# A change to a kernel

A Trainium2 kernel in raw Bass. Each change is traced through the code before it is run; then its result is given, and at the end why.

## The inputs

From the reference program:

~~~python
D_MODEL = 1024
BATCH = 1
SEQ = 512
DEPTH = 1
D_MIX = D_MODEL
N_MIXERS = 4
GROUP_W = D_MIX // N_MIXERS
HEAD_DIM = 64
N_HEADS_G = GROUP_W // HEAD_DIM
SSD_STATE = 128
SSD_CONV = 4
SSD_CHUNK = 128
RWKV_DECAY_LORA = 32
RWKV_A_LORA = 32
RWKV_GATE_LORA = 64
RWKV_GN_EPS = 64e-5
GLA_DK = GROUP_W // 2
GLA_HEAD_K = GLA_DK // N_HEADS_G
GLA_GATE_LORA = 16
GLA_GATE_TAU = 16.0
GLA_CHUNK = 64
MLSTM_CONV = 4
MLSTM_CHUNK = 64
N_EXPERTS = 32
TOP_K = 4
D_EXPERT = D_MODEL
SWIGLU_LIMIT = 7.0
SWIGLU_ALPHA = 1.702
EXPERT_BLOCK = 128
PLE_DIM = 256
DEEPNORM_ALPHA = (2 * DEPTH) ** 0.25
DEEPNORM_BETA = (8 * DEPTH) ** -0.25
LN_EPS = 1e-5
NORM_EPS = 1e-5
SSD_SPLITS = (GROUP_W, GROUP_W, SSD_STATE, SSD_STATE, N_HEADS_G)
RWKV_SPLITS = (GROUP_W, GROUP_W, GROUP_W, RWKV_DECAY_LORA, RWKV_A_LORA, RWKV_GATE_LORA)
GLA_SPLITS = (GLA_DK, GLA_DK, GROUP_W, GLA_GATE_LORA, GROUP_W)
MLSTM_SPLITS = (GROUP_W, GROUP_W, GROUP_W, N_HEADS_G, N_HEADS_G, GROUP_W)
DEPTH_2 = 2
def setup_inputs(seed=0):
    out = dict(first_inputs(seed))
    for name, value in second_inputs(seed + 1).items():
        if name != "x":
            out[name + "_2"] = value
    return out
def setup_inputs(seed=0):
    import zlib
    import numpy as np
    out = dict(_drawn_inputs(seed))
    spreads = {}
    factors = {'mlstm_i_b': 8.0,
     'da_lambda_2': 3.295,
     'da_norm_g_2': 21.443,
     'hg_lb_fwd_2': 8.0,
     'hg_lb_bwd_2': 8.0,
     'hg_norm_g_2': 29.585,
     'conv_b_2': 6.618,
     'mem_2': 3.163,
     'w_mem_kv_2': 3.192}
    for name, (base, spread) in spreads.items():
        noise = np.random.default_rng([zlib.crc32(name.encode()), seed]).standard_normal(out[name].shape)
        drawn = base * np.exp(spread * noise) if base else spread * noise
        out[name] = __import__('jax').numpy.asarray(drawn.astype(out[name].dtype))
    for name, factor in factors.items():
        out[name] = (out[name] * factor).astype(out[name].dtype)
    return out
~~~

## The kernel

This version passes the check below. Parts that the changes do not touch are left out, as marked.

~~~python
from contextlib import ExitStack, contextmanager
import numpy as np
import concourse.bass as bass
from concourse import mybir
F32 = mybir.dt.float32
I32 = mybir.dt.int32
F32R = mybir.dt.float32r
ALU = mybir.AluOpType
ACT = mybir.ActivationFunctionType
AX = mybir.AxisListType
P = 128
S = 512
NT = S // P
D = 1024
# ... lines 15 to 17 left out
FF = 2816
FT = FF // P
# ... lines 20 to 46 left out
def constants():
# ... lines 48 to 59 left out
    quad = (s // 4 == t // 4) & (s <= t)
# ... lines 61 to 138 left out
def stage(nc, *names):
    with ExitStack() as ctx:
        sems = [ctx.enter_context(nc.semaphore(n)) for n in names]
# ... lines 142 to 146 left out
def lasting(nc, *names):
    with ExitStack() as ctx:
        sems = [ctx.enter_context(nc.semaphore(n)) for n in names]
# ... lines 150 to 164 left out
class Kit:
    def __init__(self, nc, const, cols):
        self.nc, self.const, self.cols, self.first, self.mu, self.made = nc, const, cols, None, None, 0
        self.spare, self.last_square, self.ahead = None, None, None
    def sb(self, ctx, name, shape, dtype=F32):
        self.made += 1
        return ctx.enter_context(self.nc.sbuf_tensor(f"{name}_{self.made}", shape, dtype))
# ... lines 172 to 179 left out
    def keep_busy(self, out, *widths):
        for n in widths:
            self.nc.tensor.matmul(out[:, 0:n], self.c("ident"), self.c("fwd", P, 0, n), start=True, stop=True)
# ... lines 183 to 194 left out
def split(K, x, high, low):
    nc = K.nc
    with stage(nc, "high_ready", "low_ready") as (block, high_ready, low_ready):
        @block.scalar
        def _(act):
            for k in range(x.shape[1]):
                nc.scalar.activation(high[:, k, :], x[:, k, :], ACT.Copy).then_inc(high_ready, 1)
        @block.vector
        def _(dve):
            for k in range(x.shape[1]):
                dve.wait_ge(high_ready, k + 1)
                nc.vector.tensor_tensor(low[:, k, :], x[:, k, :], high[:, k, :], ALU.subtract).then_inc(low_ready, 1)
def project(K, w, n_tiles, kt, high, low, n, out, residual=None, alpha=1.0, ring=4):
# ... lines 208 to 210 left out
    with ExitStack() as ctx:
        raw = K.sb(ctx, "w_raw", [P, ring, kt * P])
# ... lines 213 to 215 left out
        with stage(nc, *[f"loaded{r}" for r in range(ring)], "high_ready", "low_ready", "product", "taken") as (block, *sems):
            loaded, (high_ready, low_ready, product, taken) = sems[:ring], sems[ring:]
            @block.sync
            def _(sp):
                for r in range(ring):
                    sp.dma_start(raw[:, r, :], w[r]).then_inc(loaded[r], 16)
                if rounds > 1:
                    with sp.Fori(1, rounds) as i:
                        for r in range(ring):
                            sp.wait_ge(low_ready, (i - 1) * ring + (r + 1))
                            sp.dma_start(raw[:, r, :], w[bass.ds(i * ring + r, 1), :, :].rearrange("a p k -> (a p) k")).then_inc(loaded[r], 16)
            @block.scalar
            def _(act):
                def round_of(i, first):
                    for r in range(ring):
# ... lines 231 to 233 left out
                        nc.scalar.activation(wh[:, r, :], raw[:, r, :], ACT.Copy).then_inc(high_ready, 1)
# ... lines 235 to 239 left out
            def _(dve):
# ... lines 241 to 249 left out
                def round_of(i, first):
                    for r in range(ring):
                        dve.wait_ge(high_ready, i * ring + (r + 1))
                        nc.vector.tensor_tensor(wl[:, r, :], raw[:, r, :], wh[:, r, :], ALU.subtract).then_inc(low_ready, 1)
# ... lines 254 to 263 left out
            def _(pe):
                def round_of(i, first):
                    for r in range(ring):
                        pe.wait_ge(high_ready, i * ring + (r + 1))
# ... lines 268 to 273 left out
                        pe.wait_ge(low_ready, i * ring + (r + 1))
# ... lines 275 to 283 left out
def parts_of(K, x, n=S):
# ... lines 285 to 294 left out
        self.K, self.x, self.m, self.mu, self.var, self.sq = K, x, m, mu, var, sq
# ... lines 296 to 305 left out
        self.K.nc.tensor.matmul(self.mu, weight, total, start=True, stop=True).then_inc(self.shift, 1)
# ... lines 307 to 327 left out
def quarter_sums(K, out, sq, weight=None, stop=False):
# ... lines 329 to 332 left out
class Norm:
    def __init__(self, K, x, gain, bias, mu, spare, sq, root, sems, idle, high=None, low=None):
        self.idle = idle
        self.K, self.x, self.gain, self.bias, self.mu, self.spare, self.sq = K, x, gain, bias, mu, spare, sq
        self.root, self.high, self.low = root, high, low
        (self.mean_ready, self.centred, self.squared, self.var_ready, self.root_ready, self.inverse, self.spread,
         self.scaled, self.biased, self.high_ready, self.low_ready) = sems
# ... lines 340 to 350 left out
    def pe_means(self, pe):
        for j in range(DT):
            mm = self.mean_part(j)
        mm.then_inc(self.mean_ready, 1)
    def pe(self, pe, between=None):
        nc, K = self.K.nc, self.K
        nc.tensor.matmul(self.spare[:, 0:P], K.c("ones"), K.c("zeros"), start=True, stop=False)
        K.keep_busy(self.idle, 384)
        for j in range(DT):
            K.keep_busy(self.idle, 192)
# ... lines 361 to 366 left out
            between()
        K.keep_busy(self.idle, 384, 384)
        self.pe_spread(pe)
# ... lines 370 to 376 stand in the diff
        self.pe_spread(pe)
        self.K.keep_busy(self.idle, 384, 384)
    def pe_quarter_mean(self, pe):
        self.K.keep_busy(self.idle, 512)
        pe.wait_ge(self.mean_ready, 1)
# ... lines 382 to 384 left out
        mm.then_inc(self.mean_ready, 1)
    def act_quarter_mean(self, act):
        self.K.nc.scalar.activation(self.root, self.mu[:, 0:P], ACT.Copy).then_inc(self.mean_ready, 1)
    def pe_spread(self, pe):
        nc, K = self.K.nc, self.K
# ... lines 390 to 404 left out
    def act_results(self, act):
        nc = self.K.nc
        for j in range(DT):
# ... lines 408 to 410 left out
            else:
                nc.scalar.activation(self.high[:, j, :], self.x[:, j, :], ACT.Identity, bias=self.bias(j)).then_inc(self.high_ready, 1)
    def act_bias(self, act, j):
        act.wait_ge(self.low_ready, j + 1)
        self.K.nc.scalar.activation(self.x[:, j, :], self.x[:, j, :], ACT.Identity, bias=self.bias(j)).then_inc(self.biased, 1)
    def dve(self, dve, mean_made):
        nc, K, x = self.K.nc, self.K, self.x
        dve.wait_ge(self.mean_ready, 2 if mean_made else 1)
# ... lines 419 to 424 left out
    def act_early(self, act, offset):
        self.K.nc.scalar.activation(offset, self.mu, ACT.Square).then_inc(self.mean_ready, 1)
        self.act_root(act)
    def dve_early(self, dve):
# ... lines 429 to 441 stand in the diff
        dve.wait_ge(self.spread, 1)
        def low_part(j):
            dve.wait_ge(self.high_ready, j + 1)
# ... lines 445 to 451 stand in the diff
            if self.high is not None and j >= 2:
                low_part(j - 2)
        if self.high is not None:
            low_part(DT - 2)
            low_part(DT - 1)
def last_norm(K, x, gain, bias, out):
    nc = K.nc
    with ExitStack() as ctx:
        sq = K.sb(ctx, "sq", [P, DT, S])
        root = K.sb(ctx, "root", [P, P])
        idle = K.ps(ctx, "idle", [P, S])
        with stage(nc, *NORM_SEMS, "stored") as (block, *sems):
            norm = Norm(K, x, gain, bias, K.mu[:, :], K.spare[:, :], lambda j: sq[:, j, :], root[:, :], sems[:-1], idle[:, :])
# ... lines 465 to 510 left out
class MemoryTiles:
    def __init__(self, K, a, mem, raw, wh, wl, out):
        self.nc, self.a, self.mem, self.raw, self.wh, self.wl, self.out = K.nc, a, mem, raw, wh, wl, out
        self.high, self.low, self.count = K.mem_parts[:, 0, :, :], K.mem_parts[:, 1, :, :], 2 * MEM_TILES
    def signals(self, sems):
        self.mem_in, self.split_h, self.split_l = sems[0:3]
        self.loaded, (self.w_high, self.w_low, self.product, self.taken), self.stored = sems[3:5], sems[5:9], sems[9:11]
    def sync_mem(self, sp):
        sp.dma_start(self.mem, self.a["mem_2"]).then_inc(self.mem_in, 16)
    def sync_load(self, sp, t):
        if t >= 2:
            sp.wait_ge(self.w_low, t - 1)
        sp.dma_start(self.raw[t % 2][:, :], self.a["w_mem_kv_2"][t // MEM_TILES][t % MEM_TILES]).then_inc(self.loaded[t % 2], 16)
# ... lines 524 to 546 left out
    def scalar_mem(self, act):
        act.wait_ge(self.mem_in, 16)
        self.nc.scalar.activation(self.high, self.mem, ACT.Copy).then_inc(self.split_h, 1)
    def scalar_high(self, act, t):
# ... lines 551 to 553 left out
        self.nc.scalar.activation(self.wh[t % 2][:, :], self.raw[t % 2][:, :], ACT.Copy).then_inc(self.w_high, 1)
# ... lines 555 to 564 left out
    def vector_low(self, dve, t):
# ... lines 566 to 568 left out
        self.nc.vector.tensor_tensor(self.wl[t % 2][:, :], self.raw[t % 2][:, :], self.wh[t % 2][:, :], ALU.subtract).then_inc(self.w_low, 1)
# ... lines 570 to 1151 left out
def opening(K, a, x, y, U, lora, gate_up, g, bonus, e):
# ... lines 1153 to 1161 left out
    with ExitStack() as c1:
        high = K.sb(c1, "x_high", [P, DT, S], F32R)
        low = K.sb(c1, "x_low", [P, DT, S], F32R)
        raw = K.sb(c1, "w_raw", [P, 2, D])
# ... lines 1166 to 1191 left out
        py, pz, pzt = ([G[:, 2 * f + i, :].rearrange("p (g t) -> p g t", t=64) for i in range(2)] for f in range(3))
# ... lines 1193 to 1215 left out
        with stage(nc, *names) as (block, *sems):
# ... lines 1217 to 1224 left out
            def _(sp):
                sp.dma_start(x[:, 0:4, :], a["x"][:, 0:4, :]).then_inc(x_in0, 16)
                sp.dma_start(raw[:, 0, :], a["w_in"][IN_ORDER[0]]).then_inc(loaded[0], 16)
                sp.dma_start(x[:, 4:8, :], a["x"][:, 4:8, :]).then_inc(x_in1, 16)
                sp.dma_start(raw[:, 1, :], a["w_in"][IN_ORDER[1]]).then_inc(loaded[1], 16)
# ... lines 1230 to 1233 left out
                for n in range(2, U_TILES):
# ... lines 1235 to 1237 left out
                    sp.wait_ge(low_ready, n - 1)
                    sp.dma_start(raw[:, n % 2, :], a["w_in"][IN_ORDER[n]]).then_inc(loaded[n % 2], 16)
                sp.wait_ge(const_in, 64)
            @block.tensor
            def _(pe):
                def tile(n, half=None):
                    o = W[:, n % 2, :]
                    ks = range(DT) if half is None else range(4 * half, 4 * half + 4)
                    if not half:
                        pe.wait_ge(high_ready, n + 1)
# ... lines 1248 to 1255 left out
                    if not half:
                        pe.wait_ge(low_ready, n + 1)
# ... lines 1258 to 1447 left out
            def _(act):
# ... lines 1449 to 1452 left out
                def high_part(n):
                    act.wait_ge(loaded[n % 2], 16 * (n // 2) + 16)
                    if n >= 2:
                        act.wait_ge(product, n - 1)
                    nc.scalar.activation(wh[:, n % 2, :], raw[:, n % 2, :], ACT.Copy).then_inc(high_ready, 1)
# ... lines 1458 to 1567 left out
            def _(dve):
# ... lines 1569 to 1572 left out
                def low_part(n):
                    dve.wait_ge(high_ready, n + 1)
                    nc.vector.tensor_tensor(wl[:, n % 2, :], raw[:, n % 2, :], wh[:, n % 2, :], ALU.subtract).then_inc(low_ready, 1)
# ... lines 1576 to 1792 left out
def arrival(K, a, x, y, gates, kept, saved, gain, bias):
    nc = K.nc
    with ExitStack() as ctx:
        high = K.sb(ctx, "y_high", [P, DT, S], F32R)
        low = K.sb(ctx, "y_low", [P, DT, S], F32R)
        raw = K.sb(ctx, "w_raw", [P, 3, D])
# ... lines 1799 to 1829 left out
        with stage(nc, *names, *NORM_SEMS) as (block, *sems):
# ... lines 1831 to 1840 left out
            def _(sp):
                def weights(n):
                    if n >= 3:
                        sp.wait_ge(w_split_l, n - 2)
                    sp.dma_start(raw[:, n % 3, :], a["w_out"][n]).then_inc(loaded[n % 3], 16)
# ... lines 1846 to 1870 left out
            def _(pe):
# ... lines 1872 to 1901 left out
                norm.mean_part(DT - 1).then_inc(norm.mean_ready, 1)
# ... lines 1903 to 1924 left out
            def _(act):
                def high_part(n):
                    act.wait_ge(loaded[n % 3], 16 * (n // 3) + 16)
                    if n >= 2:
                        act.wait_ge(product, n - 1)
                    nc.scalar.activation(wh[:, n % 2, :], raw[:, n % 3, :], ACT.Copy).then_inc(w_split_h, 1)
# ... lines 1931 to 1947 left out
            def _(dve):
                step = Own(dve, own)
                def low_part(n):
# ... lines 1951 to 1954 left out
                    nc.vector.tensor_tensor(wl[:, n % 2, :], raw[:, n % 3, :], wh[:, n % 2, :], ALU.subtract).then_inc(w_split_l, 1)
                for k in range(DT):
                    dve.wait_ge(y_split_h, k + 1)
                    nc.vector.tensor_tensor(low[:, k, :], y[:, k, :], high[:, k, :], ALU.subtract).then_inc(y_split_l, 1)
                    if k == 1:
                        dve.wait_ge(loaded[0], 16)
                        nc.vector.tensor_copy(wh[:, 0, :], raw[:, 0, :]).then_inc(first_split_h, 1)
# ... lines 1962 to 2001 left out
CW = 2048
SLOTS = P
AHEAD = 2
HELD, RAW = 6, 8
# ... lines 2006 to 2008 left out
PAIRS = 6
FEW, WIDE = 2 * PAIRS, EXPERTS - 2 * PAIRS
UNITS = WIDE + PAIRS
# ... lines 2012 to 2031 left out
def mixture(K, a, x, place_y, gates, kept, saved, gain, shift):
# ... lines 2033 to 2035 left out
    with ExitStack() as ctx:
# ... lines 2037 to 2059 left out
        with ExitStack() as held:
# ... lines 2061 to 2079 left out
            raw = K.sb(held, "raw", [P, HELD, CW])
# ... lines 2081 to 2095 left out
        before = y[:, 0, P:2 * P - EXPERTS].rearrange("p (j e) -> p j e", j=NT - 1)
# ... lines 2097 to 2101 left out
        late = sg[:, 0:P].rearrange("p (j e) -> p j e", j=NT)
        with stage(nc, *[f"loaded{r}" for r in range(RAW)], *[f"more_loaded{r}" for r in range(2 * PARTS)], "pair_gates", "first_mask", "first_placed", "first_high", "picked", "rank_made", "ranks_ready", "order_made", "order_ready", "back_made", "back_ready", "late_mixed", "mask_ready", "placed", "few_ready", "number_ready", "g_high", "copied", "gates_turned",
# ... lines 2104 to 2135 left out
            def _(sp):
# ... lines 2137 to 2173 left out
                sp.wait_ge(used, (UNITS - 1) * CHUNKS + 8)
                for n in range(3):
                    ple.sync_gate(sp, n)
                sp.wait_ge(scattered, (UNITS + PAIRS) * 16)
# ... lines 2178 to 2181 left out
            def _(pool):
# ... lines 2183 to 2238 left out
                pool.wait_ge(scattered, (UNITS + PAIRS) * 16)
# ... lines 2240 to 2392 left out
            def _(act):
                def high_part(n, m):
                    piece, arrived, count = slot_of(n, m)
                    act.wait_ge(arrived, count)
                    if m >= PARTS:
                        act.wait_ge(used, n.at * CHUNKS + (m - PARTS + 1))
                    elif n.behind:
                        act.wait_ge(used, n.at * CHUNKS + ((5, 6, 11, 12)[m] - CHUNKS))
                    elif not n.first:
                        act.wait_ge(used, n.at * CHUNKS + (m - PARTS + 1))
                    nc.scalar.activation(wh[:, m % PARTS, :], piece, ACT.Copy).then_inc(w_high, 1)
# ... lines 2404 to 2474 left out
            def _(dve):
# ... lines 2476 to 2611 left out
                nc.vector.tensor_tensor(late, place, room.unsqueeze(1).to_broadcast([P, NT, EXPERTS]), ALU.is_ge).then_inc(late_ready, 1)
                dve.wait_ge(late_ready, 1)
                nc.vector.tensor_tensor(late, late, ranked, ALU.mult).then_inc(late_ready, 1)
# ... lines 2615 to 2637 left out
                dve.wait_ge(used, UNITS * CHUNKS)
# ... lines 2639 to 2641 left out
class RestOfExperts:
    def __init__(self, K, ctx, sems, over, over_ready, x_in, w, bias, late, out, pu, pd):
        self.nc, self.over, self.over_ready, self.x_in, self.w, self.bias, self.late, self.out, self.pd = K.nc, over, over_ready, x_in, w, bias, late, out, pd
        self.pg, self.pv = pu[:, 0:2, :], pu[:, 2:4, :]
        (self.ones_ready, self.x_loaded, self.loaded, self.up, self.clipped, self.sigmoid, self.value, self.glu, self.down, self.added) = sems
# ... lines 2647 to 2661 left out
    def sync(self, sp, used):
        with self.some(sp):
            sp.wait_ge(used, UNITS * CHUNKS)
            sp.dma_start(self.x[:, :, :], self.x_in).then_inc(self.x_loaded, 16)
            with sp.Fori(0, EXPERTS) as e:
                sp.wait_ge(self.added, e * DT + 2)
                sp.dma_start(self.gate[:, :], self.late[bass.ds(e, 1), :].to_broadcast([P, S])).then_inc(self.loaded, 16)
# ... lines 2669 to 2675 left out
    def tensor(self, pe, y_ready):
        nc, wt = self.nc, self.wt
        with self.some(pe):
            pe.wait_ge(y_ready, UNITS * 2)
# ... lines 2680 to 2712 left out
    def vector(self, dve, used):
        nc, gt, vl, value = self.nc, self.gt, self.vl, self.value
        with self.some(dve):
            dve.wait_ge(used, UNITS * CHUNKS)
# ... lines 2717 to 2742 left out
class Embedding:
    def __init__(self, K, ctx, sems, a, x, gain, bias, acc, bank, mu, spare):
        self.K, self.nc, self.a, self.x, self.acc, self.bank = K, K.nc, a, x, acc, bank
# ... lines 2746 to 2762 left out
        self.y_in, self.loaded = sems[:NT], sems[NT:NT + 3]
# ... lines 2764 to 2771 left out
    def sync_gate(self, sp, n):
        if n >= 3:
            sp.wait_ge(self.w_split_l, n - 2)
        sp.dma_start(self.raw[:, n % 3, :], self.a["ple_gate_w"][n]).then_inc(self.loaded[n % 3], 16)
# ... lines 2776 to 2778 left out
    def tensor(self, pe):
        K, nc, x, norm, acc, bank = self.K, self.nc, self.x, self.norm, self.acc, self.bank
# ... lines 2781 to 2828 left out
        norm.mean_part(DT - 1).then_inc(norm.mean_ready, 1)
# ... lines 2830 to 2841 left out
    def scalar(self, act):
        nc, acc, norm = self.nc, self.acc, self.norm
        def high_part(n):
            act.wait_ge(self.loaded[n % 3], 16 * (n // 3) + 16)
            if n >= 2:
                act.wait_ge(self.product, n - 1)
            nc.scalar.activation(self.wh[:, n % 2, :], self.raw[:, n % 3, :], ACT.Copy).then_inc(self.w_split_h, 1)
# ... lines 2849 to 2871 left out
    def vector(self, dve):
        nc, x, high, low, g = self.nc, self.x, self.high, self.low, self.g
        def low_part(n):
            dve.wait_ge(self.w_split_h, n + 1)
            nc.vector.tensor_tensor(self.wl[:, n % 2, :], self.raw[:, n % 3, :], self.wh[:, n % 2, :], ALU.subtract).then_inc(self.w_split_l, 1)
# ... lines 2877 to 2898 left out
def first_block(K, a, x, outer):
    nc = K.nc
    with ExitStack() as ctx:
# ... lines 2902 to 2904 left out
        with ExitStack() as c2:
# ... lines 2906 to 2913 left out
            U = K.sb(c2, "U", [P, U_TILES, S])
            K.first = K.sb(c2, "first", [P, FIRST_W])
            gate_up = K.sb(c2, "gate_up", [P, P])
            lora = K.sb(c2, "lora", [P, 256])
            g = K.sb(c2, "g", [P, 2, S])
            bonus = K.sb(c2, "bonus", [P, 2, S])
            e = K.sb(c2, "gla_decay", [P, 2, S])
# ... lines 2921 to 2925 left out
            arrival(K, a, x, y, gates, kept, saved, lambda t: K.col("ln1_g", t), lambda t: K.col("ln1_b", t))
            K.mu = K.ps(outer, "x_mu", [P, S])
            mixture(K, a, x, y, gates, kept, saved, lambda t: K.col("ln2_g", t), lambda t: K.col("ln2_b", t))
# ... lines 2929 to 2934 stand in the diff
QUADS = ["hff", "hfb", "hq", "sums", "z0", "z1", "z2", "att", "vt", "hout", "dq", "dk", "dv"]
TILE_AT = [16, 17, 18, 19, 12, 13, 14, 15, 24, 25, 26, 27, 20, 21, 22, 23] + list(range(12)) + [32, 33, 34, 28, 29, 30, 31, 35]
NTILE = 36
T_FF, T_Q, T_I, T_FB, T_DQ, T_DK, T_DV, T_MX, T_G = 0, 4, 8, 12, 16, 20, 24, 28, 31
OUT_UNITS = [(t, f) for f in (0, 1) for t in range(4)] + [(t, f) for t in range(4, 8) for f in (0, 1)]
def mixers(K, a, layer, x, cs, sn, gain, bias):
    nc = K.nc
    lam_init = 0.8 - 0.6 * float(np.exp(-0.3 * layer))
    share = 1.0 - lam_init
    with ExitStack() as ctx:
        with ExitStack() as c0:
            high = K.sb(c0, "x_high", [P, DT, S], F32R)
            low = K.sb(c0, "x_low", [P, DT, S], F32R)
            raw = K.sb(c0, "w_raw", [P, 3, D])
            wh = K.sb(c0, "w_high", [P, FIRST_TILES, D], F32R)
            wl = K.sb(c0, "w_low", [P, 2, D], F32R)
        with ExitStack() as c1:
# ... lines 2952 to 2956 left out
            quad = {}
            late = {}
            for name in QUADS:
                with ExitStack() as c2:
                    if name == "dq":
                        late["da_parts"] = K.sb(c2, "da_parts", [P, 2, H, S], F32R)
                    if name == "sums":
# ... lines 2964 to 2969 stand in the diff
            ends = K.sb(c1, "ends", [P, H, NT])
            lb = K.sb(c1, "lb", [P, 3, 2, H])
            eps = K.sb(c1, "eps", [P, 2])
# ... lines 2973 to 2983 left out
            kk = [quad["hff"], quad["hfb"]]
            q, b, att, vt, hout = quad["hq"], quad["sums"], quad["att"], quad["vt"], quad["hout"]
            z = [quad["z0"], quad["z1"], quad["z2"]]
            dq, dk, dv = quad["dq"], quad["dk"], quad["dv"]
            dvt, hgate, mx, dout = quad["hff"], quad["hfb"], quad["hq"], quad["sums"]
            prob, mem_kv, mout = quad["z0"], quad["vt"], quad["z1"]
            hsq, hsd, dsq = quad["z1"], quad["z2"][:, 0, :], quad["z2"][:, 0:2, :]
            dsd = quad["z2"][:, 2, :].rearrange("p (h t) -> p h t", t=P)
            xsq = [quad["z0"], quad["z1"]]
            dparts = late["da_parts"]
# ... lines 2994 to 3001 stand in the diff
            mvt = attt[:, 1024:2048].rearrange("p (t c) -> p t c", t=2)
            kv_k = mem_kv[:, 0:2, :].rearrange("p a (h m) -> p (a h) m", m=MEM)
            kv_v = mem_kv[:, 2:4, :].rearrange("p a (h m) -> p (a h) m", m=MEM)
# ... lines 3005 to 3018 left out
            def unit_width(n):
                return D if n < NTILE else 6 * P
            def raw_of(n):
                return ahead[n][0] if n < given else raw[:, n % 3, 0:unit_width(n)]
            def high_of(n):
                return ahead[n][1] if n < given else wh[:, n % 3, 0:unit_width(n)]
# ... lines 3025 to 3037 left out
            names = ["loaded0", "loaded1", "loaded2", "mem_in", "high_ready", "low_ready", "product", "taken", "lam_prod", "lam_sum",
# ... lines 3039 to 3046 left out
            with stage(nc, *names) as (block, *sems):
                (loaded0, loaded1, loaded2, mem_in, high_ready, low_ready, product, taken, lam_prod, lam_sum,
# ... lines 3049 to 3059 left out
                x_low = norm.low_ready
# ... lines 3061 to 3064 left out
                def _(sp):
                    if given:
                        sp.dma_start(raw[:, 0, :], a["w_in_2"][layer][TILE_AT[3]]).then_inc(loaded[0], 16)
                        sp.dma_start(raw[:, 1, :], a["w_in_2"][layer][TILE_AT[4]]).then_inc(loaded[1], 16)
                        sp.dma_start(raw[:, 2, :], a["w_in_2"][layer][TILE_AT[5]]).then_inc(loaded[2], 16)
                    for n in range(2 * given, NTILE + len(OUT_UNITS)):
                        if n >= 3:
                            sp.wait_ge(low_ready, n - 2)
                        if n >= NTILE:
                            t, f = OUT_UNITS[n - NTILE]
                            src = a["w_out_2"][layer][t][:, f * 6 * P:(f + 1) * 6 * P]
                        else:
                            src = a["w_in_2"][layer][TILE_AT[n]]
                        sp.dma_start(raw[:, n % 3, 0:unit_width(n)], src).then_inc(loaded[n % 3], 16)
                        if n == 1 and layer == 0:
                            sp.dma_start(pos[:, :], a["positions_2"].to_broadcast([P, S])).then_inc(positions_in, 16)
# ... lines 3081 to 3089 stand in the diff
                    if given:
                        pool.wait_ge(low_ready, given)
                    nc.gpsimd.memset(att[:, :, :], 0.0).then_inc(cleared, 1)
                    pool.wait_ge(chunk_done, 4)
                    nc.gpsimd.memset(att[:, :, :], 0.0).then_inc(cleared, 1)
                @block.tensor
                def _(pe):
                    def room_for(n):
                        if n >= 31:
                            pe.wait_ge(taken, n)
                        elif n >= 2:
                            pe.wait_ge(taken, n - 1)
                    def tile(n, half=None):
                        o = bank_of(n)
                        ks = range(DT) if half is None else range(4 * half, 4 * half + 4)
                        if not half:
                            pe.wait_ge(high_ready, n + 1 - given)
# ... lines 3107 to 3111 left out
                        if not half:
                            pe.wait_ge(low_ready, n + 1)
# ... lines 3114 to 3118 left out
                    def first_tiles():
                        for k in range(DT):
                            c = slice(k * P, (k + 1) * P)
                            pe.wait_ge(norm.high_ready, k + 1)
                            for n in range(FIRST_TILES):
                                if k == 0 and n >= given:
                                    pe.wait_ge(high_ready, n + 1)
# ... lines 3126 to 3129 left out
                        for n in range(FIRST_TILES):
                            pe.wait_ge(low_ready, n + 1)
# ... lines 3132 to 3285 left out
                    def turn_mem(t):
# ... lines 3287 to 3289 left out
                        else:
                            pe.wait_ge(mem_in, 16)
# ... lines 3292 to 3297 left out
                    def d_means(heads):
                        pe.wait_ge(d_squared, heads[-1] + 1)
                        if heads[0] == 0:
                            pe.wait_ge(taken, NTILE)
# ... lines 3302 to 3313 left out
                    def out_unit(i, between=None):
# ... lines 3315 to 3317 left out
                        pe.wait_ge(high_ready, n + 1 - given)
# ... lines 3319 to 3335 left out
                        pe.wait_ge(low_ready, n + 1)
# ... lines 3337 to 3340 left out
                    def mem_scores(n):
                        h, j = steps[n]
                        if j == 0:
                            pe.wait_ge(taken, (30, 30, 31, NTILE)[h])
                        if n == 0:
                            pe.wait_ge(mem_in, 16)
# ... lines 3347 to 3465 left out
                    for i in range(4, len(OUT_UNITS)):
                        if i == len(OUT_UNITS) - 3:
                            early.pe_shift(pe, dv[:, 0, :])
                        out_unit(i, squares if i == len(OUT_UNITS) - 1 else None)
                    early.pe_offset(pe, 7)
                @block.scalar
                def _(act):
                    def high_part(n):
                        act.wait_ge(loaded[n % 3], 16 * ((n - given) // 3) + 16)
                        if n >= 3:
                            act.wait_ge(product, n - 2)
                        nc.scalar.activation(high_of(n), raw_of(n), ACT.Copy).then_inc(high_ready, 1)
                    def next_part(u):
                        n = NTILE + len(OUT_UNITS) + u
                        act.wait_ge(loaded[n % 3], 16 * ((n - given) // 3) + 16)
                        nc.scalar.activation(next_high[u], next_raw[u], ACT.Copy)
                    def take(n):
                        act.wait_ge(product, n + 1)
                        func = ACT.Sigmoid if n < T_Q else ACT.Copy
                        scale = 0.125 if T_DQ <= n < T_DK else P ** -0.5 if T_MX <= n < T_G or n == NTILE - 1 else 1.0
                        nc.scalar.activation(destination[n], bank_of(n), func, scale=scale).then_inc(taken, 1)
                    def after(n):
                        take(n)
                        high_part(n + 3)
# ... lines 3490 to 3699 left out
                    high_part(NTILE + 3)
# ... lines 3701 to 3705 left out
                    high_part(NTILE + 4)
                    act.wait_ge(d_normed, H)
                    y_high(dout[:, 3, :], 11)
                    for i in range(5, len(OUT_UNITS)):
                        high_part(NTILE + i)
                    early.act_warm(act)
                    for j in (0, 1):
                        early.act_square(act, j)
                    next_part(0)
                    next_part(1)
# ... lines 3716 to 3721 stand in the diff
                def _(dve):
                    step = Own(dve, own)
                    def low_part(n):
                        if n >= given:
                            dve.wait_ge(high_ready, n + 1 - given)
                        if n >= 2:
                            dve.wait_ge(product, n - 1)
                        nc.vector.tensor_tensor(wl[:, n % 2, 0:unit_width(n)], raw_of(n), high_of(n), ALU.subtract).then_inc(low_ready, 1)
# ... lines 3730 to 3744 left out
                    def clamp(d):
# ... lines 3746 to 3751 left out
                        if layer:
# ... lines 3753 to 3875 left out
                    def h_norm(h):
                        dve.wait_ge(h_spread, h + 1)
                        nc.vector.scalar_tensor_tensor(hout[:, h, :], hout[:, h, :], K.col("hg_norm_g_2", layer), L[:, h, :], ALU.mult, ALU.mult).then_inc(h_normed, 1)
# ... lines 3879 to 3886 left out
                    def d_norm(h):
                        dve.wait_ge(d_spread, h + 1)
                        spread = acc[:, 0, :] if h < 3 else X1[:, :]
                        nc.vector.scalar_tensor_tensor(dout[:, h, :], dout[:, h, :], K.col("da_norm_g_2", layer), spread, ALU.mult, ALU.mult).then_inc(d_normed, 1)
# ... lines 3891 to 3893 left out
                    def out_take(t):
                        dve.wait_ge(product, NTILE + OUT_UNITS.index((t, 1)) + 1)
# ... lines 3896 to 4075 left out
                    for t in (6, 7):
                        dve.wait_ge(product, NTILE + OUT_UNITS.index((t, 1)) + 1)
                        early.dve_take(dve, t, L[:, t % 4, :])
            K.last_square = kk[1][:, 3, :]
            K.ahead = list(zip(next_raw, next_high))
def feed_forward(K, a, layer, x, gain, bias):
    nc = K.nc
    w_up, w_down = a["w_up_2"][layer], a["w_down_2"][layer]
    wcol, bcol = COLS["conv_w_2"][0] + 3 * 2 * FT * layer, COLS["conv_b_2"][0] + 2 * FT * layer
    PART = FT // 2
    UP = 2 * FT
    UNITS = UP + 2 * DT
    with ExitStack() as ctx:
# ... lines 4089 to 4092 left out
        hh = K.sb(ctx, "h_high", [P, FT, S], F32R)
        hl = K.sb(ctx, "h_low", [P, FT, S], F32R)
        raw = K.sb(ctx, "w_raw", [P, 3, PART * P])
        whs = K.sb(ctx, "w_high", [P, 2 * D + PART * P], F32R)
        wl = K.sb(ctx, "w_low", [P, 2, PART * P], F32R)
        with ExitStack() as c1:
            next_cv = K.sb(c1, "ahead", [P, 2, D], F32R)
# ... lines 4100 to 4104 left out
        with stage(nc, "loaded0", "loaded1", "loaded2", "high_ready", "low_ready", "product", "centre", "sides", "silu", "full", "done",
                   "done_low", "taken", *EARLY_SEMS, *NORM_SEMS) as (block, *sems):
            loaded = sems[:3]
            high_ready, low_ready, product, centre, sides, silu, full, done, done_low, taken = sems[3:13]
            norm = Norm(K, x, gain, bias, K.mu[:, :], K.spare[:, :], None, cv[:, 0, 0:P], sems[13 + len(EARLY_SEMS):], ps[:, 0, 0, :], high, low)
            early = Early(K, x, 7, K.mu[:, :], K.spare[:, :], lambda j: sq[:, j, :], sems[13:13 + len(EARLY_SEMS)])
            ahead = K.ahead
            next_high = [next_cv[:, 0, :], next_cv[:, 1, :], whs[:, PART * P:PART * P + D]]
            following = FIRST_TILES if layer == 0 else 0
# ... lines 4114 to 4129 stand in the diff
                    elif u < UP:
                        src = w_up[u // 2][:, u % 2 * DT * P:(u % 2 + 1) * DT * P]
                    else:
                        t, f = (u - UP) // 2, u % 2
                        src = w_down[t][:, f * PART * P:(f + 1) * PART * P]
                    sp.dma_start(raw[:, u % 3, 0:width(u)], src).then_inc(loaded[u % 3], 16)
            @block.tensor
            def _(pe):
                def up_low(u):
                    o = ps[:, u // 2 % 2, u % 2, :]
                    pe.wait_ge(low_ready, u + 1)
                    for k in range(DT):
                        c = slice(k * P, (k + 1) * P)
                        mm = nc.tensor.matmul(o, wl[:, u % 2, c], high[:, k, :], start=False, stop=(k == DT - 1))
                    mm.then_inc(product, 1)
                def first_up():
# ... lines 4146 to 4163 stand in the diff
                        nc.tensor.matmul(o, wh(u)[:, c], low[:, k, :], start=False, stop=False)
                    up_low(u)
                def down(t, f, between=None):
                    u, o = UP + 2 * t + f, acc[:, t % 2, :]
                    if t >= 2 and f == 0:
# ... lines 4169 to 4175 stand in the diff
                        nc.tensor.matmul(o, wh(u)[:, c], hl[:, f * PART + k, :], start=False, stop=False)
                    if between is not None:
                        between()
                    pe.wait_ge(low_ready, u + 1)
# ... lines 4180 to 4185 left out
                def squares():
                    early.pe_start(pe)
                    for j in range(DT - 1):
# ... lines 4189 to 4195 stand in the diff
                    down(t, 1, squares if t == DT - 1 else None)
                early.pe_offset(pe, DT - 1)
# ... lines 4198 to 4212 stand in the diff
                def middle(n, g):
                    act.wait_ge(product, 2 * n + g + 1)
                    o = n + FT * g
                    nc.scalar.activation(cv[:, g, :], ps[:, n % 2, g, :], ACT.Identity, bias=K.cols[:, bcol + o:bcol + o + 1],
                                         scale=K.cols[:, wcol + 2 * FT + o:wcol + 2 * FT + o + 1]).then_inc(centre, 1)
# ... lines 4218 to 4227 stand in the diff
                    act.wait_ge(sides, n * 4 + 4)
                    nc.scalar.activation(sg[:, :], cv[:, 0, :], ACT.Silu).then_inc(silu, 1)
                    act.wait_ge(full, n + 1)
                    nc.scalar.activation(hh[:, n, :], sg[:, :], ACT.Copy).then_inc(done, 1)
                for u in range(UP + 2, UNITS):
                    high_part(u)
                early.act_warm(act)
                for i in range(following - 1):
                    next_part(i)
                for j in range(DT - 1):
                    early.act_square(act, j)
                if following:
                    next_part(2)
                early.act_square(act, DT - 1)
# ... lines 4242 to 4249 stand in the diff
                def left(n, g):
                    dve.wait_ge(centre, 2 * n + g + 1)
                    o = wcol + n + FT * g
                    nc.vector.scalar_tensor_tensor(cv[:, g, 1:S], ps[:, n % 2, g, 0:S - 1], K.cols[:, o:o + 1], cv[:, g, 1:S],
                                                   ALU.mult, ALU.add).then_inc(sides, 1)
                def right(n, g):
                    dve.wait_ge(sides, 4 * n + 2 * g + 1)
                    o = wcol + 4 * FT + n + FT * g
                    nc.vector.scalar_tensor_tensor(cv[:, g, 0:S - 1], ps[:, n % 2, g, 1:S], K.cols[:, o:o + 1], cv[:, g, 0:S - 1],
                                                   ALU.mult, ALU.add).then_inc(sides, 1)
                def take(t):
                    dve.wait_ge(product, UP + 2 * t + 2)
# ... lines 4262 to 4266 left out
                for n in range(FT):
# ... lines 4268 to 4280 left out
                for t in range(DT):
                    if t:
                        low_part(UP + 2 * t)
                        take(t - 1)
                        low_part(UP + 2 * t + 1)
# ... lines 4286 to 4289 left out
                dve.wait_ge(product, UNITS)
                early.dve_take(dve, DT - 1, acc[:, (DT - 1) % 2, :])
        K.last_square = sq[:, DT - 1, :]
        K.ahead = [(raw[:, i, 0:D], next_high[i]) for i in range(FIRST_TILES)]
# ... lines 4294 to 4297 left out
        K.spare = K.ps(ctx, "x_var", [P, S])
        for layer in range(2):
# ... lines 4300 to 4346 left out
        K = Kit(nc, const, cols)
        K.mem_parts = mem_parts
# ... lines 4349 to 4361 left out
~~~

## The check

Each version is built for the chip and then run in the instruction-level simulator with its race detector on. The run must end, and the outputs must be finite and agree with the reference within bounds. A version can fail by a data race, a semaphore race, a deadlock, NaN or inf, wrong values, a read of memory that it has not written, or a refusal by the build. The simulator fills memory that was never written with NaN and refuses most reads of bytes that still belong to an earlier tile.

## Change 1, to the kernel above

~~~diff
--- before.py
+++ after.py
@@ -370,7 +370,7 @@
         K.keep_busy(self.idle, 384, 384)
     def pe_early(self, pe, last, offset):
         quarter_sums(self.K, self.spare, last)
-        self.K.keep_busy(self.idle, 512)
+        self.K.keep_busy(self.idle, 192)
         pe.wait_ge(self.mean_ready, 1)
         quarter_sums(self.K, self.spare, offset, self.K.c("minus128", P, 0, 1).to_broadcast([P, 32]), True).then_inc(self.var_ready, 1)
         self.K.keep_busy(self.idle, 384, 384)
@@ -429,13 +429,12 @@
         nc, x = self.K.nc, self.x
         def centre(j):
             nc.vector.tensor_tensor(x[:, j, :], x[:, j, :], self.mu, ALU.subtract).then_inc(self.centred, 1)
-        dve.wait_ge(self.mean_ready, 1)
-        centre(0)
-        centre(1)
+        for j in range(3):
+            centre(j)
         dve.wait_ge(self.root_ready, 1)
         nc.vector.reciprocal(self.root, self.root).then_inc(self.inverse, 1)
-        centre(2)
         centre(3)
+        centre(4)
         self.dve_results(dve, centre)
     def dve_results(self, dve, centre=None):
         nc, x = self.K.nc, self.x
@@ -445,7 +444,7 @@
             nc.vector.scalar_tensor_tensor(self.low[:, j, :], x[:, j, :], self.bias(j), self.high[:, j, :], ALU.add, ALU.subtract).then_inc(self.low_ready, 1)
         for j in range(DT):
             if centre is not None:
-                if j in (2, 3, 4, 5):
+                if j in (3, 4, 5):
                     centre(j + 2)
                 dve.wait_ge(self.centred, j + 1)
             nc.vector.scalar_tensor_tensor(x[:, j, :], x[:, j, :], self.gain(j), self.spare, ALU.mult, ALU.mult).then_inc(self.scaled, 1)
@@ -2929,6 +2928,7 @@
         c1.close()
 MIX_TILES = 12
 FIRST_TILES = 3
+FIRST_UNITS = 4
 TWO_PI_HI = 6.28125
 TWO_PI_LO = float(2 * np.pi - 6.28125)
 ROUND = 1.5 * 2.0 ** 23
@@ -2964,6 +2964,8 @@
                         late["ahead_0"] = K.sb(c2, "ahead", [P, 2, D], F32R)
                     if name == "z0":
                         late["ahead_1"] = K.sb(c2, "ahead", [P, 2, D], F32R)
+                    if name == "z2":
+                        late["ahead_2"] = K.sb(c2, "ahead", [P, D], F32R)
                     if name == "dv":
                         late["positions"] = K.sb(c2, "positions", [P, S], I32)
                 quad[name] = K.sb(c1, name, [P, H, S])
@@ -2994,8 +2996,8 @@
             ahead, given = K.ahead, 0 if K.ahead is None else FIRST_TILES
             queries = quad["hq"][:, :, :].rearrange("p h s -> p (h s)")
             totals = quad["sums"][:, :, :].rearrange("p h s -> p (h s)")
-            next_raw = [queries[:, 0:D], queries[:, D:2 * D], totals[:, 0:D]]
-            next_high = [late["ahead_0"][:, 1, :], late["ahead_1"][:, 0, :], late["ahead_1"][:, 1, :]]
+            next_raw = [queries[:, 0:D], queries[:, D:2 * D], totals[:, 0:D], quad["z1"][:, 2:4, :].rearrange("p h s -> p (h s)")]
+            next_high = [late["ahead_0"][:, 1, :], late["ahead_1"][:, 0, :], late["ahead_1"][:, 1, :], late["ahead_2"][:, :]]
             pos, angle, turns = late["positions"], dk[:, 0, :], dk[:, 1, :]
             attt = att[:, :, :].rearrange("p h s -> p (h s)")
             pT = attt[:, 0:1024].rearrange("p (a t q) -> p a t q", a=2, q=P)
@@ -3081,9 +3083,9 @@
                         if n == T_MX + 3:
                             sp.wait_ge(chunk_done, 8)
                             sp.dma_start(mem_kv[:, :, :].rearrange("p h (a m) -> p (h a) m", m=MEM), a["mem_kv"][layer]).then_inc(mem_in, 16)
-                    for u in range(FIRST_TILES):
+                    for u in range(FIRST_UNITS):
                         n = NTILE + len(OUT_UNITS) + u
-                        sp.wait_ge(low_ready, n - 2)
+                        sp.wait_ge(low_ready, min(n - 2, NTILE + len(OUT_UNITS)))
                         sp.dma_start(next_raw[u], a["w_up_2"][layer][u // 2][:, u % 2 * D:(u % 2 + 1) * D]).then_inc(loaded[n % 3], 16)
                 @block.gpsimd
                 def _(pool):
@@ -3716,6 +3718,7 @@
                     for j in range(2, 6):
                         early.act_square(act, j)
                     next_part(2)
+                    next_part(3)
                     for j in (6, 7):
                         early.act_square(act, j)
                 @block.vector
@@ -4114,16 +4117,18 @@
             def width(u):
                 return DT * P if u < UP or u >= UNITS else PART * P
             def raw_of(u):
-                return ahead[u][0] if u < FIRST_TILES else raw[:, u % 3, 0:width(u)]
+                return ahead[u][0] if u < FIRST_UNITS else raw[:, u % 3, 0:width(u)]
             def wh(u):
-                if u < FIRST_TILES:
+                if u < FIRST_UNITS:
                     return ahead[u][1]
                 at = u % 3 * D if u < UP else (2 * D, 0)[u % 2]
                 return whs[:, at:at + width(u)]
+            def landed(u):
+                return 16 * (u // 3 - (1 if u % 3 == 0 else 0))
             @block.sync
             def _(sp):
-                for u in range(FIRST_TILES, UNITS + following):
-                    if u >= 6:
+                for u in range(FIRST_UNITS, UNITS + following):
+                    if u >= FIRST_UNITS + 3:
                         sp.wait_ge(low_ready, u - 2)
                     if u >= UNITS:
                         src = a["w_in_2"][layer + 1][TILE_AT[u - UNITS]]
@@ -4146,18 +4151,18 @@
                     for k in range(DT):
                         c = slice(k * P, (k + 1) * P)
                         pe.wait_ge(norm.high_ready, k + 1)
-                        for u in range(FIRST_TILES):
+                        for u in range(FIRST_UNITS):
                             nc.tensor.matmul(ps[:, u // 2 % 2, u % 2, :], wh(u)[:, c], high[:, k, :], start=(k == 0), stop=False)
                         pe.wait_ge(norm.low_ready, k + 1)
-                        for u in range(FIRST_TILES):
+                        for u in range(FIRST_UNITS):
                             nc.tensor.matmul(ps[:, u // 2 % 2, u % 2, :], wh(u)[:, c], low[:, k, :], start=False, stop=False)
-                    for u in range(FIRST_TILES):
+                    for u in range(FIRST_UNITS):
                         up_low(u)
                 def up(n, g):
                     u, o = 2 * n + g, ps[:, n % 2, g, :]
                     if n >= 2 and g == 0:
                         pe.wait_ge(sides, 4 * (n - 1))
-                    pe.wait_ge(high_ready, u + 1 - FIRST_TILES)
+                    pe.wait_ge(high_ready, u + 1 - FIRST_UNITS)
                     for k in range(DT):
                         c = slice(k * P, (k + 1) * P)
                         nc.tensor.matmul(o, wh(u)[:, c], high[:, k, :], start=(k == 0), stop=False)
@@ -4169,7 +4174,7 @@
                         pe.wait_ge(taken, t - 1)
                     if t == 0:
                         pe.wait_ge(done_low, (f + 1) * PART)
-                    pe.wait_ge(high_ready, u + 1 - FIRST_TILES)
+                    pe.wait_ge(high_ready, u + 1 - FIRST_UNITS)
                     for k in range(PART):
                         c = slice(k * P, (k + 1) * P)
                         nc.tensor.matmul(o, wh(u)[:, c], hh[:, f * PART + k, :], start=(f == 0 and k == 0), stop=False)
@@ -4189,7 +4194,7 @@
                         early.pe_square(pe, j)
                 norm.pe_early(pe, K.last_square, sg[:, :])
                 first_up()
-                for u in range(FIRST_TILES, UP):
+                for u in range(FIRST_UNITS, UP):
                     up(u // 2, u % 2)
                 for t in range(DT):
                     down(t, 0, shift if t == DT - 1 else None)
@@ -4198,15 +4203,15 @@
             @block.scalar
             def _(act):
                 def high_part(u):
-                    act.wait_ge(loaded[u % 3], 16 * (u // 3))
+                    act.wait_ge(loaded[u % 3], landed(u))
                     if u > UP:
                         act.wait_ge(product, u - 1)
-                    else:
+                    elif u >= FIRST_UNITS + 3:
                         act.wait_ge(product, u - 2)
                     nc.scalar.activation(wh(u), raw_of(u), ACT.Copy).then_inc(high_ready, 1)
                 def next_part(i):
                     u = UNITS + i
-                    act.wait_ge(loaded[u % 3], 16 * (u // 3))
+                    act.wait_ge(loaded[u % 3], landed(u))
                     if i == 2:
                         act.wait_ge(product, UNITS - 1)
                     nc.scalar.activation(next_high[i], raw[:, u % 3, 0:D], ACT.Copy)
@@ -4218,10 +4223,12 @@
                 norm.act_early(act, sg[:, :])
                 norm.act_results(act)
                 for n in range(FT):
-                    if n < FT - 1:
+                    if n == 0:
+                        high_part(FIRST_UNITS)
+                    elif 1 < n < FT - 1:
                         high_part(2 * n + 3)
                     middle(n, 0)
-                    high_part(2 * n + 4 if n < FT - 1 else UP + 1)
+                    high_part(FIRST_UNITS + 1 if n == 0 else 2 * n + 4 if n < FT - 1 else UP + 1)
                     middle(n, 1)
                     if n < DT:
                         norm.act_bias(act, n)
@@ -4242,8 +4249,8 @@
             @block.vector
             def _(dve):
                 def low_part(u):
-                    if u >= FIRST_TILES:
-                        dve.wait_ge(high_ready, u + 1 - FIRST_TILES)
+                    if u >= FIRST_UNITS:
+                        dve.wait_ge(high_ready, u + 1 - FIRST_UNITS)
                     if u >= 2:
                         dve.wait_ge(product, u - 1)
                     nc.vector.tensor_tensor(wl[:, u % 2, 0:width(u)], raw_of(u), wh(u), ALU.subtract).then_inc(low_ready, 1)
~~~

### Trace

1. The diff in order:
- `pe_early`: filler matmul width 512 becomes 192, in the `idle` bank.
- `dve_early`: the wait on `mean_ready` goes; `centre` runs 0, 1, 2, then the reciprocal, then 3 and 4.
- `dve_results`: the in-loop `centre` is called for j = 3, 4, 5.
- `FIRST_UNITS = 4`; new `ahead_2` ([P, D], F32R) in the place of `z2`; `next_raw[3]` = `z1[:, 2:4, :]`.
- `mixers` sync: four early loads, with waits `min(n - 2, 52)`; ACT gains `next_part(3)`.
- `feed_forward`: `raw_of`, `wh`, `landed`, the load loop, PE loops, `high_ready` counts, the ACT order and `low_part` shift from 3 to 4 given units.

2. `keep_busy` of width 192: reads `fwd` columns 0 to 192 and writes `idle[:, 0:192]`. The same width is already used in `Norm.pe`. It increments nothing, so it closes.

3. Centre count. Before the loop: 0 to 4. In the loop: j=3 gives 5, j=4 gives 6, j=5 gives 7. Each index is centred once, and index j is waited for by `wait_ge(self.centred, j + 1)`. At j=2, `centred` 3 is there. At j=7, 8 is there, made at j=5. The order is sound.

4. The removed `dve.wait_ge(self.mean_ready, 1)`. Can `centre(0)` read `mu` before it is written? `mu` is written by the Early matmul of the stage before, and `pe_early` writes only `spare`. The values are there at stage start. However, `act_early` runs `activation(offset, self.mu, ACT.Square)` on ACT, and its increment was what held DVE back. Now ACT and DVE both read the `mu` bank with nothing between them on the printed lines. The Trainium skill's PSUM page says two engines on one bank and quadrant collide, reads against reads included. Whether lines before `dve_early` add a wait is not printed. This stands as a possible bank conflict (B), in `feed_forward`, which runs after `mixers`.

5. `ahead_2` and `z2`. The tile takes 4096 bytes, and `z2` is [P, 4, 512] fp32 = 8192 bytes, allocated after the inner stack closes, so it covers the first half, `z2[:, 0:2, :]`. That is also `dsq`. `next_part(3)` comes on ACT after `act.wait_ge(d_normed, H)`, and `d_norm` waits for `d_spread`, which follows the use of the squares. This closes.

6. `next_raw[3]` is `z1[:, 2:4, :]`, also part of `mout` and `xsq[1]`. Do the early squares live there? `K.last_square = kk[1][:, 3, :]` puts square 7 in `hfb`; the lambda for the others is not printed. For `mout`: the DMA waits for `low_ready` 52, whose last increment `low_part(51)` waits for `product` 50. Fourteen output units, covering both halves f, are then multiplied, so all the y parts made from `mout` exist. No failure follows from the printed lines.

7. The loads of `mixers` by hand, layer 0, `given` = 0. NTILE + 16 = 52.
- u=0: n=52, waits 50, `loaded[52 % 3]` = `loaded[1]`.
- u=1: n=53, waits 51, `loaded[2]`.
- u=2: n=54, waits 52, `loaded[0]`.
- u=3: n=55, waits min(53, 52) = 52, `loaded[55 % 3]` = `loaded[1]`.

The wait count is reachable, since `low_ready` ends at 52. The destinations differ: `queries[:, 0:D]` for u=0 and `z1[:, 2:4, :]` for u=3.

8. Can both DMAs on `loaded[1]` be in flight together? n=49 has landed when u=0 is issued, because `low_ready` 50 includes unit 49. `loaded[1]` then holds 17 × 16 = 272. n=52 raises it to 288 and n=55 to 304. Between their issues SP waits only for `low_ready` 51 and 52. Those come from `low_part(50)` and `low_part(51)`, which need `high_part(50)`, `high_part(51)` and `product` up to 50. `high_part(51)` is before `next_part(0)` on ACT, so none of these depends on unit 52 having landed. No consumer of `queries` stands before the issue of u=3.

9. The waits: `next_part(0)` has n=52 and waits for 16 × (52 // 3) + 16 = 288. `next_part(3)` has n=55 and waits for 16 × 18 + 16 = 304, the full total. The wait for 288 is the one at issue. The Trainium skill's DMA page says completion is not FIFO per issuing engine, and that two DMAs in flight sharing one semaphore can pass a wait before the first has landed. Increments of n=55 can therefore meet the 288 while n=52 is still in flight, and ACT would then read `queries[:, 0:D]` unlanded. Both DMAs being on the SP queue does not order them.

10. Does earlier reuse have the same gap? For n=3, SP waits for `low_ready` 1, which needs `high_part(0)` and so the landing of n=0 on `loaded[0]`. A middle trip, n=30, waits 28, unit 27's low part, again the previous user of its semaphore. The old u=0, 1, 2 used slots 1, 2, 0, one each, with n-3 landed. Only the new fourth load breaks the pattern: it would need evidence of unit 52, and `min` caps the wait below it.

11. Layer 1, `given` = 3: `next_part(0)` waits 16 × (49 // 3) + 16 = 272 and `next_part(3)` waits 16 × 17 + 16 = 288. The same pair shares `loaded[1]`, so the fault repeats.

12. `feed_forward` counts. Loads u=4, 5, 6 go to slots 1, 2, 0 with `landed` 16, 16, 16. u=7 waits `low_ready` 5, so unit 4 has landed; `landed(7)` = 32. u=9: 16 × (3 - 1) = 32, after 6 and 9. Sound. The ACT order is 4, 5, 6, then 7 and 8 at n=2, up to 43 and 44 at n=20 and 45 at n=21; each unit appears once. `wh(7)` reuses the place of `wh(4)` after `product` 5. `first_up` uses banks (0,0), (0,1), (1,0), (1,1), all distinct. `up(4)` waits `high_ready` 1. These close. Whether feed-forward tiles cover the bytes of `z1` or `z2` too early rests on unprinted layout lines.

13. Weighing: the forecast is a semaphore race on `loaded[1]` in the first `mixers` call. The missing order exists on every schedule and is met before the possible `mu` bank conflict of step 4. The latter depends on read against read being counted. A semaphore race is expected to be reported first.

Verdict before the run: it fails with a semaphore race (chance of passing: 10 in 100).

### Result

The version failed with a semaphore race.

~~~text
SemaphoreRace: SP (I-9835) increments semaphore 101:loaded1 from 288 to 304 and is not ordered after Activation (I-13291)'s wait for it >= 288, which can be met by SP (I-9829) (incremented it to 288) and also by this update: on hardware the wait may pass after either.
~~~

## Trying a fix

Steps 8 to 10 found this fault: I-9829 is unit 52's load on `loaded1` (to 288), I-9835 unit 55's (to 304), and I-13291 is the wait in `next_part(0)`. SP must see 288 before issuing unit 55, in layer 1 likewise 272.

~~~diff
--- before.py
+++ after.py
@@ -3087,4 +3087,6 @@
                         n = NTILE + len(OUT_UNITS) + u
                         sp.wait_ge(low_ready, min(n - 2, NTILE + len(OUT_UNITS)))
+                        if u >= 3:
+                            sp.wait_ge(loaded[n % 3], 16 * ((n - given) // 3))
                         sp.dma_start(next_raw[u], a["w_up_2"][layer][u // 2][:, u % 2 * D:(u % 2 + 1) * D]).then_inc(loaded[n % 3], 16)
                 @block.gpsimd
~~~

The new wait is for 16 × 18 = 288, or 16 × 17 = 272 in layer 1, reached by loads SP issued before, so it cannot deadlock. It orders the last increment after those that `next_part(0)` counts. The first loads of `feed_forward` use three different semaphores. What remains is a hidden second fault: left-out lines place the next tiles around `z1` and `z2`, and both engines read `mu`. Chance of passing: 70 in 100.

The patched version failed with a data race.

~~~text
PsumBankConflict: PSUM bank conflict (core 0): DVE READ(x_mu_87) and the earlier Activation READ(x_mu_87) both use PSUM bank 0, partitions 0-31, and nothing orders them: the earlier instruction is Activation instruction #1132 and engine DVE is only synchronized with Activation instructions through #1131. Two engines may not access one 2048-byte PSUM bank within the same 32-partition quadrant at the same time, reads included and whether or not their bytes overlap (here partitions 0-127 on Activation and 0-127 on DVE): the bank is one single-ported RAM per partition and the hardware does not arbitrate. On trn2 the NEFF runs to completion and NRT reports TRAINIUM_NC_ERROR_TYPE_PSUM_COLLISION (NRT_EXEC_COMPLETED_WITH_ERR, code 1004), a colliding read can return corrupted data and a colliding Activation or DVE write is mostly dropped; measured for every pairing of a PE write, an Activation read or write and a DVE read or write in one block, clean across quadrants and across banks. Order the two with a semaphore wait, or put them on different banks. (neuron-cc's scheduler fences such pairs
~~~

### A second try, on top of the first

The first try's cause is not refuted: the race on `loaded1` is no longer reported, and a second fault shows, the one step 4 left open. ACT #1132 and a DVE instruction both read `x_mu_87` in bank 0, partitions 0 to 127 each, and DVE is synchronized only through ACT #1131; the message's end is cut. The printed lines point to `act_early`, which reads `self.mu` for the Square and then increments `mean_ready`, and to `dve_early`, where `centre(0)` reads `self.mu`. The change removed `dve.wait_ge(self.mean_ready, 1)` from between them. A repair can make the first centre follow that Square. The removed wait does so, since the increment sits on the reading instruction itself; the new order of the centres can stay.

~~~diff
--- before.py
+++ after.py
@@ -430,4 +430,5 @@
         def centre(j):
             nc.vector.tensor_tensor(x[:, j, :], x[:, j, :], self.mu, ALU.subtract).then_inc(self.centred, 1)
+        dve.wait_ge(self.mean_ready, 1)
         for j in range(3):
             centre(j)
~~~

With the wait back, DVE reads the `mu` bank only after the Square that increments `mean_ready`, so the two reads are ordered. The increment in `act_early` needs nothing from DVE's centres on the printed lines, and the kernel before the change had the same wait, so no deadlock is expected. What remains is the placing of `next_raw[3]` in `z1` and of `ahead_2` under `z2` against left-out tiles, which could still give wrong values or a refused read. Chance of passing: 77 in 100.

The patched version passed the check.

The run confirms both waits together; the patched version was not run on a chip. The patch cures both faults: unit 55's load now follows unit 52's landing, and the first centre follows the Square. It gives up the overlap of those two loads and the earlier start of `centre(0)`. A semaphore of its own for the fourth load would keep the overlap. The first wait alone did not suffice, and the second alone was not run.

## Why change 1 failed

Two rules decide the case. By the Trainium skill's DMA page, two DMAs in flight on one semaphore can fill each other's count. A load's increment that a wait for another load on the same semaphore did not count is safe only when it is ordered after the wait or after the increments that the wait counted. Before the change, each early load had a slot of its own, and SP's wait for `low_ready` covered that slot's previous unit. The fourth load shares its semaphore with unit 52, and its wait for `low_ready`, capped at 52 by `min`, does not cover that unit.

The second rule is the one that step 4 names: two engines may not use one bank and quadrant at once, reads included. The wait for `mean_ready` that the change removed had kept DVE's centres behind ACT's Square, though `mu` itself was complete.

Both faults can be met on a chip: ACT could copy stale parts of `queries[:, 0:D]`, and colliding reads of `mu` can return wrong data.

The trace in hindsight. The forecast was right. Steps 7 to 9 decided it, and step 13 rightly expected the semaphore race to be reported first.

Step 4 says that `pe_early` writes only `spare`. Its `keep_busy` calls also write the `idle` bank, which does not bear on `mu`. The step left a possible bank conflict open. The run of the first try settled it: the check counts a read against a read, and the conflict was real.

Steps 6 and 12 left the space of `z1` and `z2` to unprinted lines. The patched version keeps that placement and passed in the simulator.

To carry over. When a load is added on a semaphore that other loads use, check each wait on that semaphore that does not count the new load: the load's increment must be ordered after that wait or after the increments that the wait counts. Before removing a wait whose data is already there, check what else it orders, two engines' reads in one PSUM bank and quadrant included.
